# A change to a kernel

A Trainium2 kernel in Tile for eight cores. Each change is traced through the code before it is run; then its result is given, and at the end why.

## The inputs

From the reference program:

~~~python
D_MODEL = 1024
BATCH = 1
SEQ = 128
DEPTH = 1
DEC_BATCH = 1
DEC_SEQ = 1024
PAST_LEN = 128
GRID_W = 64
N_HEADS_A = 8
HEAD_K = 128
HEAD_V = 128
D_A = N_HEADS_A * HEAD_V
N_GROUPS_B = 4
GROUP_B = 128
D_B = N_GROUPS_B * GROUP_B
CHUNK = 32
EPS = 1e-6
SPLITS = (D_A, 2 * D_A, 3 * D_A, 4 * D_A, 5 * D_A, 5 * D_A + D_B, 5 * D_A + 2 * D_B,
          5 * D_A + 2 * D_B + D_MODEL)
D_IN = 5 * D_A + 2 * D_B + 2 * D_MODEL
kernel_name = "hgrn2_fnet_gated_diffusion_step"
_drawn_inputs = setup_float32
def setup_float32(seed: int = 0) -> dict:
    key = jax.random.key(0)
    ks = jax.random.split(key, 16)
    D = D_MODEL
    f32 = jnp.float32
    return {
        "x_prompt": jax.random.normal(ks[0], (BATCH, SEQ, D), f32),
        "x_sample": jax.random.normal(ks[1], (DEC_BATCH, DEC_SEQ, D), f32),
        "state_hgrn": 0.3 * jax.random.normal(ks[2], (DEC_BATCH, DEPTH, 2, N_HEADS_A, HEAD_K, HEAD_V), f32),
        "c": jax.random.normal(ks[3], (DEC_BATCH, D), f32),
        "c_ctx": jax.random.normal(ks[4], (D,), f32),
        "norm_w": 1.0 + 0.01 * jax.random.normal(ks[5], (DEPTH, D), f32),
        "w_ada": 0.5 * D ** -0.5 * jax.random.normal(ks[6], (DEPTH, D, 3 * D), f32),
        "b_ada": 0.02 * jax.random.normal(ks[7], (DEPTH, 3 * D), f32),
        "w_in": D ** -0.5 * jax.random.normal(ks[8], (DEPTH, D, D_IN), f32),
        "lb_raw": 0.5 * jax.random.normal(ks[9], (DEPTH, 2, D_A), f32),
        "gnorm_w": 1.0 + 0.01 * jax.random.normal(ks[10], (DEPTH, D_A), f32),
        "w_pa": D_A ** -0.5 * jax.random.normal(ks[11], (DEPTH, D_A, D), f32),
        "w_pb": D_B ** -0.5 * jax.random.normal(ks[12], (DEPTH, D_B, D), f32),
        "w_o": D ** -0.5 * jax.random.normal(ks[13], (DEPTH, D, D), f32),
        "final_norm_w": 1.0 + 0.01 * jax.random.normal(ks[14], (D,), f32),
    }
def setup_float32(seed=0):
    import zlib
    import numpy as np
    out = dict(_drawn_inputs(seed))
    spreads = {}
    factors = {'state_hgrn': 200.0, 'norm_w': 16.872, 'gnorm_w': 200.0, 'final_norm_w': 179.858}
    for name, (base, spread) in spreads.items():
        noise = np.random.default_rng([zlib.crc32(name.encode()), seed]).standard_normal(out[name].shape)
        drawn = base * np.exp(spread * noise) if base else spread * noise
        out[name] = __import__('jax').numpy.asarray(drawn.astype(out[name].dtype))
    for name, factor in factors.items():
        out[name] = (out[name] * factor).astype(out[name].dtype)
    return out
def setup_inputs():
    return {k: jnp.asarray(v).astype(jnp.bfloat16) for k, v in setup_float32(0).items()}
~~~

## The kernel

This version passes the check below. Lines that stand in the diff are not repeated here, as marked.

~~~python
import numpy as np
# ... lines 2 to 7 stand in the diff
AF = mybir.ActivationFunctionType
ALU = mybir.AluOpType
ALL = ("core_a", "core_b", "hbm")
EPS = 1e-6
T = 1152
NCH = 9
# ... lines 14 to 19 stand in the diff
        "gnorm_w": (None, ALL),
    }
def _tables():
    bf = ml_dtypes.bfloat16
    nf = 256
    freqs = 1.0 / (10000.0 ** (np.arange(nf, dtype=np.float64) / nf))
    def emb(n):
        a = np.arange(n, dtype=np.float64)[:, None] * freqs[None, :]
        return np.concatenate([np.sin(a), np.cos(a)], axis=-1).astype(bf)
    def dft(n, scale):
        j = np.arange(n)
        a = 2 * np.pi * ((j[:, None] * j[None, :]) % n) / n
        return (np.cos(a) * scale), (np.sin(a) * scale)
    cl, sl = dft(1024, 1 / 32.0)
    cp, sp = dft(128, 1 / np.sqrt(128.0))
    cc, sc = dft(128, 1 / np.sqrt(128.0))
    chan = np.concatenate(
        [cc.reshape(128, 2, 64), -sc.reshape(128, 2, 64)], axis=2
    ).transpose(1, 0, 2)
    s = np.arange(32)
    masks = np.zeros((6, 32, 32), np.uint8)
    masks[0] = np.eye(32)
    for i, m in enumerate((1, 2, 4, 8, 16)):
        same = (s[:, None] // (2 * m)) == (s[None, :] // (2 * m))
# ... lines 44 to 65 stand in the diff
    tab = {k: nc.inline_tensor(v, name="tab_" + k) for k, v in _tables().items()}
    y_prompt, y_sample, new_state = outs
    w_in = ins["w_in"]
    xs_d = ins["x_sample"]
    xp_d = ins["x_prompt"]
    from contextlib import ExitStack
    with ExitStack() as es:
        sb = es.enter_context(tc.sbuf_pool(name="sb", bufs=1))
# ... lines 74 to 154 stand in the diff
        nc.scalar.activation(csig[:], pc[:], AF.Sigmoid)
        csil = sb.tile([128, 8, 2], BF, name="csil")
        nc.vector.tensor_mul(
            csil[:].rearrange("p k v -> p v k"), csig[:].rearrange("p (v k) -> p v k", v=2), pc[:].rearrange("p (v k) -> p v k", v=2)
        )
        pm = bank([2, 384])
        for k in range(8):
            nc.tensor.matmul(pm[:], csil[:, k, :], wada[:, k, :], start=k == 0, stop=k == 7)
        mrow = sb.tile([2, 384], F32, name="mrow")
        nc.vector.tensor_add(mrow[:], pm[:], bada[:])
        mall = sb.tile([16, 384], F32, name="mall")
        with tc.collective(replica_groups=GROUPS, shared_outs=[mall[:]], sems=1) as cc:
            inc = cc.remote_dma_broadcast_einops(mall[:], mrow[:], remote_sem=cc.sems[0], repeat="R p c -> S (R p) c")
            cc.wait_inc(cc.sems[0], inc, acquire=[mall[:]])
        pmt = bank([128, 3, 16])
        for j in range(3):
            nc.tensor.transpose(pmt[:, j, :], mall[:, j * 128 : j * 128 + 128], identf[:])
        modt = sb.tile([128, 2, 24], F32, name="modt")
        for v in range(2):
            nc.vector.tensor_copy(
                modt[:, v, :].rearrange("p (r j) -> p j r", j=3), pmt[:].rearrange("p j (r v) -> p j r v", v=2)[:, :, :, v]
            )
        amul = sb.tile([128, 2, 8], F32, name="amul")
        for v in range(2):
# ... lines 179 to 224 stand in the diff
        qp_b = sb.tile([128, T], BF, name="qp_b")
        ksum = sb.tile([128, T], BF, name="ksum")
        za = sb.tile([128, T], BF, name="za")
# ... lines 228 to 296 stand in the diff
            kb_l, kb_r = lr(ks_b)
            if m <= 16:
                qc = wk.tile([128, T], BF, name="qc")
                kc = wk.tile([128, T], BF, name="kc")
                qc_l, qc_r = lr(qc)
                kc_l, kc_r = lr(kc)
                nc.vector.tensor_copy(qc_r, qf_r)
                nc.gpsimd.tensor_copy(qc_l, qb_l)
                nc.vector.tensor_copy(kc_l, kf_l)
                nc.scalar.copy(kc_r, kb_r)
                diag_level(li + 1, kc, qc)
            elif m == 32:
# ... lines 309 to 320 stand in the diff
            else:
# ... lines 322 to 337 stand in the diff
                        eng(
# ... lines 339 to 364 stand in the diff
                for n in range(nn):
                    nc.tensor.transpose(p[:, n, :], kk[:, (c0 + n) * 128 : (c0 + n) * 128 + 128], ident[:])
                nc.scalar.copy(kt[:, c0 : c0 + nn, :], p[:, 0:nn, :])
        stb = sb.tile([128, 2, 8, 128], BF, name="stb")
        stf = [s0[:, 0, :], s0[:, 1, :]]
# ... lines 370 to 376 stand in the diff
                n = st if d == 0 else 7 - st
# ... lines 378 to 433 stand in the diff
            p = bank([128, 512])
            for n in range(t0 // 128, (t0 + nn) // 128):
                o = p[:, n * 128 - t0 : n * 128 - t0 + 128]
                nc.tensor.matmul(o, vt[:, n, :], attf[:, n, :], start=True, stop=n == 8)
# ... lines 438 to 487 stand in the diff
            for d in range(nd):
                c0 = (d0 + d) * 128
                for k in range(8):
                    nc.tensor.matmul(po[:, d, :], wo[:, k, c0 : c0 + 128], mg[:, k, :], start=k == 0, stop=k == 7)
                q = d0 + d
                nc.vector.scalar_tensor_tensor(
                    z[:, q, 0:128], po[:, d, 0:128], modt[:, 0, 16 + q : 17 + q], xot[:, q, 0:128], op0=ALU.mult, op1=ALU.add
                )
                nc.vector.scalar_tensor_tensor(
                    z[:, q, 128:144], po[:, d, 128:144], modt[:, 1, 16 + q : 17 + q], xot[:, q, 128:144], op0=ALU.mult, op1=ALU.add
                )
        ys = cpool.tile([128, 1024], BF, name="ys")
        yp = cpool.tile([16, 1024], BF, name="yp")
        for (y, lo, n) in ((ys, 0, 128), (yp, 128, 16)):
            p = bank([128, 1024], BF)
            for k in range(8):
                nc.tensor.transpose(p[0:n, k * 128 : k * 128 + 128], z[:, k, lo : lo + n], ident[:])
            junk = wk.tile([128, 1024], BF, name="junk")
            s2 = wk.tile([128, 1], F32, name="s2")
            nc.scalar.activation(junk[0:n, :], p[0:n, :], AF.Square, accum_out=s2[0:n, :])
            s3 = wk.tile([128, 1], F32, name="s3")
            nc.vector.tensor_scalar(s3[0:n, :], s2[0:n, :], 1.0 / 1024, EPS, op0=ALU.mult, op1=ALU.add)
            nc.gpsimd.tensor_tensor(s3[0:n, :], s3[0:n, :], nhalf[0:n, 0:1], op=ALU.pow)
            nc.vector.scalar_tensor_tensor(y[:], p[0:n, :], s3[0:n, :], fnw[0:n, :], op0=ALU.mult, op1=ALU.mult)
        ysall = wpa
        ypall = wo[0:16]
        with tc.collective(replica_groups=GROUPS, shared_outs=[ysall[:], ypall], sems=2) as cc:
            i1 = cc.remote_dma_broadcast_einops(ysall[:], ys[:], remote_sem=cc.sems[0], repeat="R p f -> S p R f")
            i2 = cc.remote_dma_broadcast_einops(ypall, yp[:], remote_sem=cc.sems[1], repeat="R p f -> S p R f")
            cc.wait_inc(cc.sems[0], i1, acquire=[ysall[:]])
            cc.wait_inc(cc.sems[1], i2, acquire=[ypall])
        nc.sync.dma_start(out=y_sample[0].rearrange("(r p) f -> p r f", p=128), in_=ysall[:])
        nc.scalar.dma_start(out=y_prompt[0].rearrange("(r p) f -> p r f", p=16), in_=ypall)
~~~

## The check

Each version is built for the chip and then run in the instruction-level simulator with its race detector on. The run must end, and the outputs must be finite and agree with the reference within bounds. A version can fail by a data race, a semaphore race, a deadlock, NaN or inf, wrong values, a read of memory that it has not written, or a refusal by the build. The simulator fills memory that was never written with NaN and refuses most reads of bytes that still belong to an earlier tile. Tile gives a tile its slot at its first write; tiles of one tag take their slots in the order in which the code first writes them, while other ready work may be reordered; a deadlock over slots is found when the kernel is built. The race detector takes semaphore waits and drains, with what follows from them, as order. Queue order serves between TensorE's matmuls and transposes, except in the row-tile case below; on another engine it does not order a compute instruction's write after an earlier compute instruction's read, whatever the distance. It also counts as data races, when nothing orders them, two engines on one PSUM bank and 32-partition quadrant, reads included; two matmuls from different row tiles of one tiling mode into one bank and quadrant; and two Pool instructions in which different Q7 cores both read or both write the same 16 partitions, the cores being counted from each operand's start partition. A wait on an engine's compute instruction covers its earlier compute instructions. Most reads of SBUF or PSUM bytes last written under another tensor's name are refused, padding included.

## Change 1, to the kernel above

~~~diff
--- before.py
+++ after.py
@@ -2,6 +2,8 @@
 import ml_dtypes
 import concourse.bass as bass
 from concourse import mybir
+from concourse.libnrt import PhysicalAddress
+from concourse.replica_groups import get_dma_mask_from_physical, logical_to_physical_core_id
 BF = mybir.dt.bfloat16
 F32 = mybir.dt.float32
 U8 = mybir.dt.uint8
@@ -14,6 +16,7 @@
 GROUPS = [list(range(8))]
 def input_shard_spec():
     return {
+        "x_sample": (None, ALL, None),
         "w_ada": (None, None, ALL),
         "b_ada": (None, ALL),
         "state_hgrn": (None, None, None, ALL, None, None),
@@ -44,22 +47,50 @@
         diff = (s[:, None] // m) != (s[None, :] // m)
         masks[i + 1] = same & diff
     masks = np.tile(masks.transpose(1, 0, 2), (4, 1, 1))
-    sel = np.zeros((16, 16, 128), np.float32)
-    for r in range(16):
-        sel[r, r, :] = 1.0
+    chan = np.stack([np.concatenate([chan[e][64 * (1 - e) : 64 * (2 - e)], chan[e][64 * e : 64 * e + 64]]) for e in range(2)])
     fl = np.zeros((1024, 1040))
     fl[:, 0:513] = cl[:, 0:513]
     fl[:, 520:1032] = sl[:, 0:512]
     return {
         "posr": emb(16),
-        "posc": emb(64),
+        "posc": np.tile(emb(64), (2, 1)),
         "fl": fl.astype(bf),
         "cp": np.concatenate([cp, sp], axis=1).astype(bf),
         "chan": np.ascontiguousarray(chan).astype(bf),
         "masks": np.ascontiguousarray(masks),
+        "perm": np.eye(128)[:, [32 * (p % 4) + p // 4 for p in range(128)]].astype(bf),
         "ident": np.eye(128).astype(bf),
         "identf": np.eye(16).astype(np.float32),
     }
+def _arms(tc):
+    for arm in tc.SwitchCoreId([mybir.EngineType.Pool], n=128):
+        me = arm.logical % 8
+        phys = [logical_to_physical_core_id(arm.logical - me + r, arm.node_id_4, trn_type="TRN2") for r in range(8)]
+        yield me, [PhysicalAddress.from_phys(p) for p in phys], [get_dma_mask_from_physical(arm.pa.phys, p) for p in phys]
+def split_engines(me, legal):
+    free = 0xFFFF
+    masks = {}
+    for r in sorted(range(8), key=lambda r: (bin(legal[r]).count("1"), (r - me) % 8)):
+        got = [1 << e for e in range(16) if legal[r] & free & (1 << e)][:2]
+        assert len(got) == 2
+        masks[r] = sum(got)
+        free &= ~masks[r]
+    return masks
+def exchange(tc, cc, sem, pieces):
+    for me, pa, legal in _arms(tc):
+        masks = split_engines(me, legal)
+        cc.remote_dma_fused(
+            [
+                bass.RemoteDMATransfer(
+                    dma_engine_mask=masks[r],
+                    pieces=[
+                        ([bass.Src(src)], [bass.Dst(dst, rid=pa[r].rid, pnc=pa[r].pnc, write_sem=sem.sem)])
+                        for src, dst in pieces(me, r)
+                    ],
+                )
+                for r in range(8)
+            ]
+        )
 def kernel(tc, ins, outs):
     nc = tc.nc
     pid = nc.partition_id()
@@ -74,81 +105,95 @@
         wk = es.enter_context(tc.sbuf_pool(name="wk", bufs=2))
         pa_cm = tc.sbuf_pool(name="pa", bufs=1)
         ap_ = pa_cm.__enter__()
-        ps = es.enter_context(tc.psum_pool(name="ps", bufs=8))
-        def bank(shape, dt=F32):
-            return ps.tile(shape, dt, tag="b", name="bank")
-        ident = sb.tile([128, 128], BF, name="ident")
-        nc.scalar.dma_start(out=ident[:], in_=tab["ident"][:, :])
-        identf = sb.tile([16, 16], F32, name="identf")
-        nc.scalar.dma_start(out=identf[:], in_=tab["identf"][:, :])
+        px_cm = tc.sbuf_pool(name="px", bufs=1)
+        px = px_cm.__enter__()
+        ps = es.enter_context(tc.psum_pool(name="ps", bufs=4))
+        def bank(shape, dt=F32, tag="s"):
+            return ps.tile(shape, dt, tag=tag, name="bank")
+        xt = sb.tile([128, 1024], BF, name="xt")
+        nc.sync.dma_start(out=xt[:], in_=xs_d[0])
         cvec = sb.tile([16, 128], BF, name="cvec")
         nc.scalar.dma_start(out=cvec[0:8, :], in_=ins["c"][0, :].rearrange("(k p) -> k p", p=128))
         nc.scalar.dma_start(out=cvec[8:16, :], in_=ins["c_ctx"][:].rearrange("(k p) -> k p", p=128))
-        wada = ap_.tile([128, 8, 384], BF, name="wada")
-        nc.scalar.dma_start(out=wada[:], in_=ins["w_ada"][0].rearrange("(k p) m -> p k m", p=128))
-        bada = sb.tile([2, 384], BF, name="bada")
-        for v in range(2):
-            nc.scalar.dma_start(out=bada[v : v + 1, :], in_=ins["b_ada"][:, :])
+        ident = sb.tile([128, 128], BF, name="ident")
+        nc.scalar.dma_start(out=ident[:], in_=tab["ident"][:, :])
         posc = sb.tile([128, 512], BF, name="posc")
-        posr = ap_.tile([128, 8, 512], BF, name="posr")
+        nc.sync.dma_start(out=posc[:], in_=tab["posc"][:, :])
+        wada = px.tile([128, 8, 384], BF, name="wada")
+        nc.sync.dma_start(out=wada[:], in_=ins["w_ada"][0].rearrange("(k p) m -> p k m", p=128))
+        rown = px.tile([128, 512], BF, name="rown")
         for h in range(2):
-            nc.sync.dma_start(out=posc[h * 64 : h * 64 + 64, :], in_=tab["posc"][:, :])
-            nc.sync.dma_start(
-                out=posr[h * 64 : h * 64 + 64, :, :],
-                in_=tab["posr"][:, :].rearrange("(i h) f -> h i f", h=2)[h : h + 1].broadcast_to([64, 8, 512]),
-            )
-        xt = ap_.tile([128, 9, 1024], BF, name="xt")
-        for i in range(8):
-            nc.sync.dma_start(out=xt[:, i, :], in_=xs_d[0, i * 128 : i * 128 + 128, :])
-        nc.sync.dma_start(out=xt[:, 8, :], in_=xp_d[0])
-        def wseg(col, n, name):
-            t = ap_.tile([128, 8, n], BF, name=name)
-            nc.sync.dma_start(out=t[:], in_=w_in[0, :, bass.ds(col, n)].rearrange("(k p) c -> p k c", p=128))
-            return t
-        w_q = wseg(pid * 128, 128, "w_q")
-        w_ff = wseg(pid * 128 + 1024, 128, "w_ff")
-        w_fb = wseg(pid * 128 + 2048, 128, "w_fb")
-        w_v = wseg(pid * 128 + 3072, 128, "w_v")
-        w_za = wseg(pid * 128 + 4096, 128, "w_za")
-        w_u = wseg((pid // 2) * 128 + 5120, 128, "w_u")
-        w_zb = wseg(pid * 64 + 5632, 64, "w_zb")
-        w_ga = wseg(pid * 128 + 6144, 128, "w_ga")
-        w_gb = wseg(pid * 128 + 7168, 128, "w_gb")
-        def col128(src, n, name, dt=BF):
-            t = sb.tile([128, n], dt, name=name)
-            nc.scalar.dma_start(out=t[:], in_=src.rearrange("(k p) -> p k", p=128))
-            return t
-        nw_b = col128(ins["norm_w"][0, :], 8, "nw_b")
-        gn_b = sb.tile([128, 1], BF, name="gn_b")
-        nc.scalar.dma_start(out=gn_b[:], in_=ins["gnorm_w"][0, :].unsqueeze(1))
-        s0 = sb.tile([128, 2, 128], BF, name="s0")
-        nc.scalar.dma_start(out=s0[:], in_=ins["state_hgrn"][0, 0, :, 0].rearrange("d c v -> c d v"))
-        masks = sb.tile([128, 6, 32], U8, name="masks")
-        nc.scalar.dma_start(out=masks[:], in_=tab["masks"][:, :, :])
-        chan = sb.tile([128, 128], BF, name="chan")
-        nc.scalar.dma_start(out=chan[:], in_=tab["chan"][bass.ds(pid % 2, 1), :, :].rearrange("a p c -> p (a c)"))
-        cp = sb.tile([128, 256], BF, name="cp")
-        nc.scalar.dma_start(out=cp[:], in_=tab["cp"][:, :])
-        xown = sb.tile([128, 1024], BF, name="xown")
-        nc.scalar.dma_start(out=xown[:], in_=xs_d[0, bass.ds(pid * 128, 128), :])
-        xpown = sb.tile([16, 1024], BF, name="xpown")
-        nc.scalar.dma_start(out=xpown[:], in_=xp_d[0, bass.ds(pid * 16, 16), :])
-        rown = sb.tile([128, 512], BF, name="rown")
-        for h in range(2):
-            nc.scalar.dma_start(
+            nc.gpsimd.dma_start(
                 out=rown[h * 64 : h * 64 + 64, :],
                 in_=tab["posr"][bass.ds(pid * 2 + h, 1), :].broadcast_to([64, 512]),
             )
-        fl = ap_.tile([128, 8, 1040], BF, name="fl")
-        nc.sync.dma_start(out=fl[:], in_=tab["fl"][:, :].rearrange("(k p) c -> p k c", p=128))
-        fnw = sb.tile([128, 1024], BF, name="fnw")
-        nc.scalar.dma_start(out=fnw[:], in_=ins["final_norm_w"][:].unsqueeze(0).broadcast_to([128, 1024]))
+        xp = px.tile([128, 1024], BF, name="xp")
+        nc.sync.dma_start(out=xp[:], in_=xp_d[0])
+        bada = sb.tile([2, 384], BF, name="bada")
+        nc.scalar.dma_start(out=bada[:], in_=ins["b_ada"][:, :].broadcast_to([2, 384]))
+        identf = sb.tile([16, 16], F32, name="identf")
+        nc.scalar.dma_start(out=identf[:], in_=tab["identf"][:, :])
+        nw_b = sb.tile([128, 8], BF, name="nw_b")
+        nc.scalar.dma_start(out=nw_b[:], in_=ins["norm_w"][0, :].rearrange("(k p) -> p k", p=128))
+        def wseg(segs, name):
+            t = ap_.tile([128, 8, 128], BF, name=name)
+            c0 = 0
+            for col, n in segs:
+                nc.sync.dma_start(
+                    out=t[:, :, c0 : c0 + n], in_=w_in[0, :, bass.ds(col, n)].rearrange("(k p) c -> p k c", p=128)
+                )
+                c0 += n
+            return t
+        w_ff = wseg([(pid * 128 + 1024, 128)], "w_ff")
+        w_fb = wseg([(pid * 128 + 2048, 128)], "w_fb")
+        w_q = wseg([(pid * 128, 128)], "w_q")
+        w_uz = wseg([(pid * 64 + 5632, 64), (pid * 64 + 5120, 64)], "w_uz")
+        w_v = wseg([(pid * 128 + 3072, 128)], "w_v")
+        masks = sb.tile([128, 6, 32], U8, name="masks")
+        nc.sync.dma_start(out=masks[:], in_=tab["masks"][:, :, :])
+        perm = sb.tile([128, 128], BF, name="perm")
+        nc.sync.dma_start(out=perm[:], in_=tab["perm"][:, :])
+        w_ga = wseg([(pid * 128 + 6144, 128)], "w_ga")
+        w_gb = wseg([(pid * 128 + 7168, 128)], "w_gb")
+        chan = sb.tile([128, 128], BF, name="chan")
+        nc.sync.dma_start(out=chan[:], in_=tab["chan"][bass.ds(pid % 2, 1), :, :].rearrange("a p c -> p (a c)"))
+        cp = sb.tile([128, 256], BF, name="cp")
+        nc.sync.dma_start(out=cp[:], in_=tab["cp"][:, :])
+        w_za = wseg([(pid * 128 + 4096, 128)], "w_za")
+        s0 = sb.tile([128, 2, 128], BF, name="s0")
+        nc.sync.dma_start(out=s0[:], in_=ins["state_hgrn"][0, 0, :, 0].rearrange("d c v -> c d v"))
+        gn_b = sb.tile([128, 1], BF, name="gn_b")
+        nc.sync.dma_start(out=gn_b[:], in_=ins["gnorm_w"][0, :].unsqueeze(1))
+        wpb = sb.tile([128, 4, 1024], BF, name="wpb")
+        nc.sync.dma_start(out=wpb[:], in_=ins["w_pb"][0].rearrange("(k p) c -> p k c", p=128))
+        wpa = sb.tile([128, 8, 1024], BF, name="wpa")
+        nc.sync.dma_start(out=wpa[:], in_=ins["w_pa"][0].rearrange("(k p) c -> p k c", p=128))
         nhalf = sb.tile([128, 9], F32, name="nhalf")
         nc.vector.memset(nhalf[:], -0.5)
         onesm = sb.tile([128, 128], BF, name="onesm")
         nc.vector.memset(onesm[:], 1.0 / 128.0)
         epsc = sb.tile([128, 1], F32, name="epsc")
         nc.vector.memset(epsc[:], EPS)
+        def normed(x, name):
+            junk = wk.tile([128, 1024], BF, name="junk")
+            ss = sb.tile([128, 1], F32, name="ss_" + name)
+            nc.scalar.activation(junk[:], x[:], AF.Square, accum_out=ss[:])
+            rstd = sb.tile([128, 1], F32, name="rstd_" + name)
+            nc.vector.tensor_scalar(rstd[:], ss[:], 1.0 / 1024, EPS, op0=ALU.mult, op1=ALU.add)
+            nc.gpsimd.tensor_tensor(rstd[:], rstd[:], nhalf[:, 0:1], op=ALU.pow)
+            xn = wk.tile([128, 1024], BF, name="xn")
+            nc.vector.tensor_scalar(xn[:], x[:], rstd[:], None, op0=ALU.mult)
+            pt = bank([128, 8, 128], BF)
+            for k in range(8):
+                nc.tensor.transpose(pt[:, k, :], xn[:, k * 128 : k * 128 + 128], ident[:])
+            return pt
+        nc.vector.tensor_add(xt[:, 512:1024], xt[:, 512:1024], posc[:])
+        nc.vector.tensor_add(xt[:, 0:512], xt[:, 0:512], rown[:])
+        pt = normed(xt, "s")
+        xg = px.tile([128, 8, 128], BF, name="xg")
+        nc.vector.tensor_copy(xg[:, 0:4], pt[:, 0:4])
+        nc.scalar.copy(xg[:, 4:8], pt[:, 4:8])
+        xall = px.tile([128, 8, 8, 128], BF, name="xall")
         pc = bank([128, 16], BF)
         nc.tensor.transpose(pc[:], cvec[:], ident[0:16, 0:16])
         csig = sb.tile([128, 16], F32, name="csig")
@@ -179,46 +224,46 @@
             nc.vector.scalar_tensor_tensor(
                 amul[:, v, :], modt[:, v, 8:16], 1.0, nw_b[:], op0=ALU.add, op1=ALU.mult
             )
+        with tc.collective(replica_groups=GROUPS, shared_outs=[xall[:]], sems=1) as cc:
+            inc = cc.remote_dma_broadcast_einops(xall[:], xg[:], remote_sem=cc.sems[0], repeat="R p k t -> S p R k t")
+            cc.wait_inc(cc.sems[0], inc, acquire=[xall[:]])
         ht = sb.tile([128, 8, T], BF, name="ht")
-        ss = sb.tile([128, 9], F32, name="ss")
-        rstd = sb.tile([128, 9], F32, name="rstd")
-        xn = xt
-        def norm_tile(i):
-            if i < 8:
-                nc.vector.tensor_add(xt[:, i, 0:512], xt[:, i, 0:512], posr[:, i, :])
-                nc.vector.tensor_add(xt[:, i, 512:1024], xt[:, i, 512:1024], posc[:])
-            junk = wk.tile([128, 1024], BF, name="junk")
-            nc.scalar.activation(junk[:], xt[:, i, :], AF.Square, accum_out=ss[:, i : i + 1])
-            nc.vector.tensor_scalar(rstd[:, i : i + 1], ss[:, i : i + 1], 1.0 / 1024, EPS, op0=ALU.mult, op1=ALU.add)
-            nc.gpsimd.tensor_tensor(rstd[:, i : i + 1], rstd[:, i : i + 1], nhalf[:, 0:1], op=ALU.pow)
-            nc.vector.tensor_scalar(xn[:, i, :], xt[:, i, :], rstd[:, i : i + 1], None, op0=ALU.mult)
-        for g, tiles in enumerate(((0, 1, 2, 3), (4, 5, 6, 7), (8,))):
-            for i in tiles:
-                norm_tile(i)
-            v = 1 if g == 2 else 0
-            n = len(tiles) * 128
-            for k in range(8):
-                pt = bank([128, 512], BF)
-                for j, i in enumerate(tiles):
-                    nc.tensor.transpose(pt[:, j * 128 : j * 128 + 128], xn[:, i, k * 128 : k * 128 + 128], ident[:])
-                nc.vector.tensor_scalar(
-                    ht[:, k, tiles[0] * 128 : tiles[0] * 128 + n],
-                    pt[:, 0:n],
-                    amul[:, v, k : k + 1],
-                    modt[:, v, k : k + 1],
-                    op0=ALU.mult,
-                    op1=ALU.add,
-                )
+        pp = normed(xp, "p")
+        for k in range(8):
+            nc.vector.tensor_scalar(
+                ht[:, k, 1024:1152], pp[:, k, :], amul[:, 1, k : k + 1], modt[:, 1, k : k + 1], op0=ALU.mult, op1=ALU.add
+            )
+        for k in range(8):
+            nc.vector.tensor_scalar(
+                ht[:, k, 0:1024].rearrange("p (r t) -> p r t", t=128),
+                xall[:, :, k, :],
+                amul[:, 0, k : k + 1],
+                modt[:, 0, k : k + 1],
+                op0=ALU.mult,
+                op1=ALU.add,
+            )
+        px_cm.__exit__(None, None, None)
+        pf_cm = tc.sbuf_pool(name="pf", bufs=1, reuse_waits="tile")
+        pf = pf_cm.__enter__()
+        fl = pf.tile([128, 8, 1040], BF, name="fl")
+        nc.sync.dma_start(out=fl[:], in_=tab["fl"][:, :].rearrange("(k p) c -> p k c", p=128))
         spans = ((0, 512), (512, 512), (1024, 128))
-        def proj(w, m, evac):
+        def proj(w, evac, perm=False):
             for t0, n in spans:
-                p = bank([128, 512])
+                p = bank([128, 512], tag="p")
                 for k in range(8):
-                    nc.tensor.matmul(p[0:m, 0:n], w[:, k, :], ht[:, k, t0 : t0 + n], start=k == 0, stop=k == 7)
-                evac(p[0:m, 0:n], t0, n)
+                    r = ht[:, k, t0 : t0 + n]
+                    o = p[:, 0:n]
+                    if perm:
+                        r = r.rearrange("p (c j s) -> p c s j", j=4, s=32)
+                        o = o.rearrange("p (c s j) -> p c s j", j=4, s=32)
+                    nc.tensor.matmul(o, w[:, k, :], r, start=k == 0, stop=k == 7)
+                evac(p[:, 0:n], t0, n)
         qs = sb.tile([128, T], BF, name="qs")
         f_f = sb.tile([128, T], F32, name="f_f")
         f_b = sb.tile([128, T], F32, name="f_b")
+        g_f = sb.tile([128, T], BF, name="g_f")
+        g_b = sb.tile([128, T], BF, name="g_b")
         ks_f = sb.tile([128, T], BF, name="ks_f")
         ks_b = sb.tile([128, T], BF, name="ks_b")
         qp_f = sb.tile([128, T], BF, name="qp_f")
@@ -228,69 +273,119 @@
         zb = sb.tile([64, T], BF, name="zb")
         ut = sb.tile([128, T], BF, name="ut")
         vt = sb.tile([128, 9, 128], BF, name="vt")
-        a2a = sb.tile([128, 8, 4, 144], BF, name="a2a")
-        nc.gpsimd.memset(a2a[64:128, :, 3, :], 0.0)
-        def a2a_view(comp, t0, n, m=128):
+        vtp = sb.tile([128, 9, 128], BF, name="vtp")
+        ya = sb.tile([128, 8, 144], BF, name="ya")
+        yb = sb.tile([64, 8, 144], BF, name="yb")
+        gates = sb.tile([128, 8, 2, 144], BF, name="gates")
+        def by_token_owner(t, t0, n):
             if t0 >= 1024:
-                return a2a[0:m, :, comp, 128:144]
+                return t[:, :, 128:144]
             s = t0 // 128
-            return a2a[0:m, s : s + n // 128, comp, 0:128]
+            return t[:, s : s + n // 128, 0:128]
         def as3(ap, t0):
             return ap.rearrange("p (s t) -> p s t", t=16 if t0 >= 1024 else 128)
         def silu_evac(dst):
             def f(p, t0, n):
-                m = p.shape[0]
                 sg = wk.tile([128, 512], BF, name="sg")
-                nc.scalar.activation(sg[0:m, 0:n], p, AF.Sigmoid)
-                nc.vector.tensor_mul(dst[0:m, t0 : t0 + n], sg[0:m, 0:n], p)
+                nc.scalar.activation(sg[:, 0:n], p, AF.Sigmoid)
+                nc.vector.tensor_mul(dst[:, t0 : t0 + n], sg[:, 0:n], p)
             return f
-        def forget_evac(f_, k_):
+        def forget_evac(f_, g_, k_):
             def f(p, t0, n):
                 nc.scalar.activation(f_[:, t0 : t0 + n], p, AF.Sigmoid)
                 nc.scalar.activation(k_[:, t0 : t0 + n], p, AF.Sigmoid, scale=-1.0)
+                nc.gpsimd.tensor_copy(g_[:, t0 : t0 + n], f_[:, t0 : t0 + n])
             return f
         def gate_evac(comp):
             def f(p, t0, n):
-                nc.scalar.activation(a2a_view(comp, t0, n), as3(p, t0), AF.Sigmoid)
+                nc.scalar.activation(by_token_owner(gates[:, :, comp, :], t0, n), as3(p, t0), AF.Sigmoid)
             return f
-        def copy_evac(dst):
-            def f(p, t0, n):
-                nc.vector.tensor_copy(dst[:, t0 : t0 + n], p)
-            return f
-        proj(w_q, 128, silu_evac(qs))
-        proj(w_ff, 128, forget_evac(f_f, ks_f))
-        proj(w_fb, 128, forget_evac(f_b, ks_b))
-        for c0 in (0, 4, 8):
-            n = min(4, 9 - c0)
-            p = bank([128, 4, 128])
-            for j in range(n):
-                for k in range(8):
-                    nc.tensor.matmul(
-                        p[:, j, :], ht[:, k, (c0 + j) * 128 : (c0 + j) * 128 + 128], w_v[:, k, :], start=k == 0, stop=k == 7
+        def uz_evac(p, t0, n):
+            nc.scalar.copy(ut[64:128, t0 : t0 + n], p[64:128])
+            sg = wk.tile([128, 512], BF, name="sg")
+            nc.scalar.activation(sg[0:64, 0:n], p[0:64], AF.Sigmoid)
+            nc.vector.tensor_mul(zb[:, t0 : t0 + n], sg[0:64, 0:n], p[0:64])
+        proj(w_ff, forget_evac(f_f, g_f, ks_f), True)
+        proj(w_fb, forget_evac(f_b, g_b, ks_b), True)
+        proj(w_q, silu_evac(qs), True)
+        proj(w_uz, uz_evac)
+        with tc.collective(replica_groups=GROUPS, shared_outs=[ut[0:64]], sems=1) as cc:
+            for me, pa, legal in _arms(tc):
+                def to(r, mask, *src_dst):
+                    return bass.RemoteDMATransfer(
+                        dma_engine_mask=mask,
+                        srcs=[bass.Src(a) for a in src_dst[:1]],
+                        dsts=[bass.Dst(src_dst[1] if src_dst else None, rid=pa[r].rid, pnc=pa[r].pnc, write_sem=cc.sems[0].sem)],
                     )
-            nc.scalar.copy(vt[:, c0 : c0 + n, :], p[:, 0:n, :])
-        nc.vector.tensor_mul(qp_f[:], qs[:], f_f[:])
-        nc.vector.tensor_mul(qp_b[:], qs[:], f_b[:])
+                cc.remote_dma_fused([to(me ^ 1, legal[me ^ 1], ut[64:128], ut[0:64])])
+                engines = split_engines(me, legal)
+                cc.remote_dma_fused([to(r, engines[r]) for r in range(8) if r != me ^ 1])
+            cc.wait_inc(cc.sems[0], 30, acquire=[ut[0:64]])
+        def proj_v():
+            for c0 in (0, 4, 8):
+                n = min(4, 9 - c0)
+                p = bank([128, 4, 128], tag="p")
+                for j in range(n):
+                    for k in range(8):
+                        nc.tensor.matmul(
+                            p[:, j, :], ht[:, k, (c0 + j) * 128 : (c0 + j) * 128 + 128], w_v[:, k, :], start=k == 0, stop=k == 7
+                        )
+                nc.scalar.copy(vt[:, c0 : c0 + n, :], p[:, 0:n, :])
+                p = bank([128, 4, 128], tag="p")
+                nc.tensor.matmul(p[:, 0:n, :], perm[:], vt[:, c0 : c0 + n, :], start=True, stop=True)
+                nc.scalar.copy(vtp[:, c0 : c0 + n, :], p[:, 0:n, :])
+        nc.vector.tensor_mul(qp_f[:], qs[:], g_f[:])
+        nc.vector.tensor_mul(qp_b[:], qs[:], g_b[:])
         nc.vector.tensor_add(ksum[:], ks_f[:], ks_b[:])
         attd = sb.tile([128, 9, 32], BF, name="attd")
         attf = sb.tile([128, 9, 128], BF, name="attf")
         nc.gpsimd.memset(attd[:], 0.0)
+        def blk(t, n, j):
+            return t[:, n * 128 : n * 128 + 128].rearrange("p (s j) -> p j s", j=4)[:, j, :]
+        def half(t, n, j):
+            return t[:, n * 128 : n * 128 + 128].rearrange("p (s j) -> p j s", j=4)[:, 2 * j : 2 * j + 2, :]
+        def chunk(t, n):
+            return t[:, n * 128 : n * 128 + 128].rearrange("p (s j) -> p j s", j=4)
         def diag_level(idx, kk, qq):
             p = bank([128, 9, 32])
             for n in range(NCH):
                 for j in range(4):
-                    t0 = n * 128 + j * 32
-                    nc.tensor.matmul(
-                        p[j * 32 : j * 32 + 32, n, :], kk[:, t0 : t0 + 32], qq[:, t0 : t0 + 32], start=True, stop=True
-                    )
+                    nc.tensor.matmul(p[j * 32 : j * 32 + 32, n, :], blk(kk, n, j), blk(qq, n, j), start=True, stop=True)
             nc.vector.copy_predicated(attd[:], masks[:, idx, :].unsqueeze(1).broadcast_to([128, 9, 32]), p[:])
+        fill = [proj_v, lambda: proj(w_ga, gate_evac(0)), lambda: proj(w_gb, gate_evac(1))]
         diag_level(0, ksum, qs)
         tot_f, tot_b = f_f, f_b
+        tob_f, tob_b = g_f, g_b
         for li, m in enumerate((1, 2, 4, 8, 16, 32, 64)):
             nb = T // (2 * m)
-            def lr(t):
-                v = t[:].rearrange("p (b h m) -> p b h m", h=2, m=m)
-                return v[:, :, 0, :], v[:, :, 1, :]
+            if m <= 16:
+                nbh = 16 // m
+                def lr(t):
+                    v = t[:].rearrange("p (b h i j) -> p h b i j", h=2, i=m, j=4)
+                    return v[:, 0], v[:, 1]
+                def tv(t):
+                    v = t[:].rearrange("p (b h j) -> p h b j", h=2, j=4)
+                    return v[:, 0], v[:, 1]
+                def bc(a):
+                    return a.unsqueeze(2).broadcast_to([128, 9 * nbh, m, 4])
+            elif m == 32:
+                def lr(t):
+                    v = t[:].rearrange("p (n s c h) -> p h n s c", h=2, c=2, s=32)
+                    return v[:, 0], v[:, 1]
+                def tv(t):
+                    v = t[:].rearrange("p (n c h) -> p h n c", h=2, c=2)
+                    return v[:, 0], v[:, 1]
+                def bc(a):
+                    return a.unsqueeze(2).broadcast_to([128, 9, 32, 2])
+            else:
+                def lr(t):
+                    v = t[:].rearrange("p (n s h i) -> p h n s i", h=2, i=2, s=32)
+                    return v[:, 0], v[:, 1]
+                def tv(t):
+                    v = t[:].rearrange("p (n h) -> p h n", h=2)
+                    return v[:, 0], v[:, 1]
+                def bc(a):
+                    return a.unsqueeze(2).unsqueeze(3).broadcast_to([128, 9, 32, 2])
             qf_l, qf_r = lr(qp_f)
             qb_l, qb_r = lr(qp_b)
             kf_l, kf_r = lr(ks_f)
@@ -309,12 +404,8 @@
                 p32 = bank([128, 9, 32])
                 for n in range(NCH):
                     for j in range(4):
-                        s0_ = n * 128 + j * 32
-                        t0 = n * 128 + (j ^ 1) * 32
                         kk, qq = (ks_f, qp_f) if j % 2 == 0 else (ks_b, qp_b)
-                        nc.tensor.matmul(
-                            p32[j * 32 : j * 32 + 32, n, :], kk[:, s0_ : s0_ + 32], qq[:, t0 : t0 + 32], start=True, stop=True
-                        )
+                        nc.tensor.matmul(p32[j * 32 : j * 32 + 32, n, :], blk(kk, n, j), blk(qq, n, j ^ 1), start=True, stop=True)
                 for j in range(4):
                     eng = nc.scalar.copy if j % 2 else nc.vector.tensor_copy
                     eng(attf[j * 32 : j * 32 + 32, :, (j ^ 1) * 32 : (j ^ 1) * 32 + 32], p32[j * 32 : j * 32 + 32])
@@ -322,16 +413,10 @@
                 for n0, nn in ((0, 8), (8, 1)):
                     p64 = bank([128, 8, 64])
                     for n in range(n0, n0 + nn):
-                        for j in range(2):
-                            s0_ = n * 128 + j * 64
-                            t0 = n * 128 + (j ^ 1) * 64
-                            kk, qq = (ks_f, qp_f) if j == 0 else (ks_b, qp_b)
+                        for j in range(4):
+                            kk, qq = (ks_f, qp_f) if j < 2 else (ks_b, qp_b)
                             nc.tensor.matmul(
-                                p64[j * 64 : j * 64 + 64, n - n0, :],
-                                kk[:, s0_ : s0_ + 64],
-                                qq[:, t0 : t0 + 64],
-                                start=True,
-                                stop=True,
+                                p64[j * 32 : j * 32 + 32, n - n0, :], blk(kk, n, j), half(qq, n, 1 - j // 2), start=True, stop=True
                             )
                     for j in range(2):
                         eng = nc.scalar.copy if j % 2 else nc.vector.tensor_copy
@@ -339,26 +424,80 @@
                             attf[j * 64 : j * 64 + 64, n0 : n0 + nn, (j ^ 1) * 64 : (j ^ 1) * 64 + 64],
                             p64[j * 64 : j * 64 + 64, 0:nn],
                         )
-            def tv(t):
-                v = t[:].rearrange("p (b h) -> p b h", h=2)
-                return v[:, :, 0], v[:, :, 1]
             tf_l, tf_r = tv(tot_f)
             tb_l, tb_r = tv(tot_b)
-            def bc(a):
-                return a.unsqueeze(2).broadcast_to([128, nb, m])
-            nc.vector.tensor_mul(qf_r, qf_r, bc(tf_l))
-            nc.vector.tensor_mul(qb_l, qb_l, bc(tb_r))
-            nc.vector.tensor_mul(kf_l, kf_l, bc(tf_r))
-            nc.vector.tensor_mul(kb_r, kb_r, bc(tb_l))
+            hf_l, hf_r = tv(tob_f)
+            hb_l, hb_r = tv(tob_b)
+            nc.vector.tensor_mul(qf_r, qf_r, bc(hf_l))
+            nc.vector.tensor_mul(qb_l, qb_l, bc(hb_r))
+            nc.vector.tensor_mul(kf_l, kf_l, bc(hf_r))
+            nc.vector.tensor_mul(kb_r, kb_r, bc(hb_l))
             ntf = sb.tile([128, nb], F32, name=f"totf{m}")
             ntb = sb.tile([128, nb], F32, name=f"totb{m}")
-            nc.vector.tensor_mul(ntf[:], tf_l, tf_r)
-            nc.vector.tensor_mul(ntb[:], tb_l, tb_r)
+            nsh = lambda t: t[:] if m == 64 else t[:].rearrange("p (b j) -> p b j", j=4 if m <= 16 else 2)
+            nc.gpsimd.tensor_mul(nsh(ntf), tf_l, tf_r)
+            nc.gpsimd.tensor_mul(nsh(ntb), tb_l, tb_r)
             tot_f, tot_b = ntf, ntb
+            if m < 64:
+                tob_f = sb.tile([128, nb], BF, name=f"tobf{m}")
+                tob_b = sb.tile([128, nb], BF, name=f"tobb{m}")
+                nc.scalar.copy(tob_f[:], ntf[:])
+                nc.scalar.copy(tob_b[:], ntb[:])
+            if fill and m in (1, 4, 16):
+                fill.pop(0)()
         for j in range(4):
             nc.gpsimd.tensor_copy(attf[j * 32 : j * 32 + 32, :, j * 32 : j * 32 + 32], attd[j * 32 : j * 32 + 32])
-        kt_f = sb.tile([128, 9, 128], BF, name="kt_f")
-        kt_b = sb.tile([128, 9, 128], BF, name="kt_b")
+        uc = qs[:].rearrange("p (n c) -> p n c", c=128)
+        for c0 in (0, 4, 8):
+            n = min(4, 9 - c0)
+            p = bank([128, 4, 128], tag="p")
+            for j in range(n):
+                nc.tensor.matmul(p[:, j, :], ut[:, (c0 + j) * 128 : (c0 + j) * 128 + 128], chan[:], start=True, stop=True)
+            nc.vector.tensor_copy(uc[:, c0 : c0 + n, :], p[:, 0:n, :])
+        pe_ = bank([64, 512], tag="p")
+        po_ = bank([64, 512], tag="p")
+        p5 = bank([64, 129], tag="p")
+        for i in range(8):
+            st, sp = i == 0, i == 7
+            nc.tensor.matmul(pe_[:], uc[:, i, 0:64], fl[:, i, 0:512], start=st, stop=sp)
+            nc.tensor.matmul(po_[:], uc[:, i, 64:128], fl[:, i, 520:1032], start=st, stop=sp)
+            nc.tensor.matmul(p5[:, 128:129], uc[:, i, 0:64], fl[:, i, 512:513], start=st, stop=sp)
+        nc.tensor.matmul(p5[:, 0:128], uc[:, 8, 0:64], cp[:, 0:128], start=True, stop=False)
+        nc.tensor.matmul(p5[:, 0:128], uc[:, 8, 64:128], cp[:, 128:256], start=False, stop=True)
+        osb = pf.tile([64, 512], F32, name="osb")
+        nc.scalar.copy(osb[:], po_[:])
+        yf = ksum[0:64]
+        nc.vector.tensor_add(yf[:, 0:512], pe_[:], osb[:])
+        nc.vector.tensor_sub(yf[:, 513:1024], pe_[:, 511:0:-1], osb[:, 511:0:-1])
+        nc.scalar.copy(yf[:, 512:513], p5[:, 128:129])
+        nc.scalar.copy(yf[:, 1024:1152], p5[:, 0:128])
+        for t0, n in ((0, 1024), (1024, 128)):
+            nc.vector.tensor_mul(by_token_owner(yb, t0, n), as3(zb[:, t0 : t0 + n], t0), as3(yf[:, t0 : t0 + n], t0))
+        rcg = sb.tile([128, 8, 2, 144], BF, name="rcg")
+        rcb = sb.tile([128, 4, 144], BF, name="rcb")
+        with tc.collective(replica_groups=GROUPS, shared_outs=[rcg[:], rcb[:]], sems=1) as cc:
+            exchange(
+                tc,
+                cc,
+                cc.sems[0],
+                lambda me, r: [
+                    (gates[:, r], rcg[:, me]),
+                    (yb[:, r], rcb[64 * (me % 2) : 64 * (me % 2) + 64, me // 2]),
+                ],
+            )
+            cc.wait_inc(cc.sems[0], 16, acquire=[rcg[:], rcb[:]])
+        proj(w_za, silu_evac(za))
+        pf_cm.__exit__(None, None, None)
+        pa_cm.__exit__(None, None, None)
+        cpool = es.enter_context(tc.sbuf_pool(name="pc", bufs=1, reuse_waits="tile"))
+        wo = cpool.tile([128, 8, 1024], BF, name="wo")
+        nc.sync.dma_start(out=wo[:], in_=ins["w_o"][0].rearrange("(k p) c -> p k c", p=128))
+        xpown = cpool.tile([16, 1024], BF, name="xpown")
+        nc.sync.dma_start(out=xpown[:], in_=xp_d[0, bass.ds(pid * 16, 16), :])
+        fnw = cpool.tile([128, 1024], BF, name="fnw")
+        nc.sync.dma_start(out=fnw[:], in_=ins["final_norm_w"][:].unsqueeze(0).broadcast_to([128, 1024]))
+        kt_f = g_f[:].rearrange("p (n c) -> p n c", c=128)
+        kt_b = g_b[:].rearrange("p (n c) -> p n c", c=128)
         for kk, kt in ((ks_f, kt_f), (ks_b, kt_b)):
             for c0, nn in ((0, 8), (8, 1)):
                 p = bank([128, 8, 128], BF)
@@ -370,7 +509,7 @@
         newst = sb.tile([128, 2, 128], BF, name="newst")
         for d, kt in enumerate((kt_f, kt_b)):
             p = bank([128, 128])
-            nc.tensor.matmul(p[:], kt[:, 8, :], vt[:, 8, :], start=True, stop=True)
+            nc.tensor.matmul(p[:], kt[:, 8, :], vtp[:, 8, :], start=True, stop=True)
             nc.scalar.copy(newst[:, d, :], p[:])
         for st in range(7):
             for d, kt in enumerate((kt_f, kt_b)):
@@ -378,56 +517,11 @@
                 nxt = n + 1 if d == 0 else n - 1
                 tot = tot_f if d == 0 else tot_b
                 p = bank([128, 128])
-                nc.tensor.matmul(p[:], kt[:, n, :], vt[:, n, :], start=True, stop=True)
+                nc.tensor.matmul(p[:], kt[:, n, :], vtp[:, n, :], start=True, stop=True)
                 cur = wk.tile([128, 128], F32, name=f"st{d}")
                 nc.vector.scalar_tensor_tensor(cur[:], stf[d], tot[:, n : n + 1], p[:], op0=ALU.mult, op1=ALU.add)
                 nc.gpsimd.tensor_copy(stb[:, d, nxt, :], cur[:])
                 stf[d] = cur[:]
-        stall = sb.tile([128, 8, 2, 128], BF, name="stall")
-        with tc.collective(replica_groups=GROUPS, shared_outs=[stall[:]], sems=1) as cc:
-            inc = cc.remote_dma_broadcast_einops(stall[:], newst[:], remote_sem=cc.sems[0], repeat="R p d v -> S p R d v")
-            cc.wait_inc(cc.sems[0], inc, acquire=[stall[:]])
-        for d in range(2):
-            nc.sync.dma_start(out=new_state[0, 0, d].rearrange("h c v -> c h v"), in_=stall[:, :, d, :])
-        proj(w_za, 128, silu_evac(za))
-        proj(w_u, 128, copy_evac(ut))
-        proj(w_zb, 64, silu_evac(zb))
-        proj(w_ga, 128, gate_evac(1))
-        proj(w_gb, 128, gate_evac(2))
-        uc = sb.tile([128, 9, 128], BF, name="uc")
-        for c0 in (0, 4, 8):
-            n = min(4, 9 - c0)
-            p = bank([128, 4, 128])
-            for j in range(n):
-                nc.tensor.matmul(p[:, j, :], ut[:, (c0 + j) * 128 : (c0 + j) * 128 + 128], chan[:], start=True, stop=True)
-            nc.vector.tensor_copy(uc[:, c0 : c0 + n, :], p[:, 0:n, :])
-        pe_ = bank([64, 512])
-        po_ = bank([64, 512])
-        p5 = bank([64, 129])
-        for i in range(8):
-            st, sp = i == 0, i == 7
-            nc.tensor.matmul(pe_[:], uc[:, i, 0:64], fl[:, i, 0:512], start=st, stop=sp)
-            nc.tensor.matmul(po_[:], uc[:, i, 64:128], fl[:, i, 520:1032], start=st, stop=sp)
-            nc.tensor.matmul(p5[:, 128:129], uc[:, i, 0:64], fl[:, i, 512:513], start=st, stop=sp)
-        nc.tensor.matmul(p5[:, 0:128], uc[:, 8, 0:64], cp[:, 0:128], start=True, stop=False)
-        nc.tensor.matmul(p5[:, 0:128], uc[:, 8, 64:128], cp[:, 128:256], start=False, stop=True)
-        osb = ap_.tile([64, 512], F32, name="osb")
-        nc.scalar.copy(osb[:], po_[:])
-        yf = sb.tile([64, T], BF, name="yf")
-        nc.vector.tensor_add(yf[:, 0:512], pe_[:], osb[:])
-        nc.vector.tensor_sub(yf[:, 513:1024], pe_[:, 511:0:-1], osb[:, 511:0:-1])
-        nc.scalar.copy(yf[:, 512:513], p5[:, 128:129])
-        nc.scalar.copy(yf[:, 1024:1152], p5[:, 0:128])
-        for t0, n in ((0, 1024), (1024, 128)):
-            nc.vector.tensor_mul(a2a_view(3, t0, n, 64), as3(zb[:, t0 : t0 + n], t0), as3(yf[:, t0 : t0 + n], t0))
-        pa_cm.__exit__(None, None, None)
-        cpool = es.enter_context(tc.sbuf_pool(name="pc", bufs=1, reuse_waits="tile"))
-        wpa = cpool.tile([128, 8, 1024], BF, name="wpa")
-        nc.sync.dma_start(out=wpa[:], in_=ins["w_pa"][0].rearrange("(k p) c -> p k c", p=128))
-        wpb = cpool.tile([64, 8, 1024], BF, name="wpb")
-        nc.sync.dma_start(out=wpb[:], in_=ins["w_pb"][0].rearrange("(k p) c -> p k c", p=64))
-        wo = cpool.tile([128, 8, 1024], BF, name="wo")
-        nc.sync.dma_start(out=wo[:], in_=ins["w_o"][0].rearrange("(k p) c -> p k c", p=128))
         gn = sb.tile([128, 1], F32, name="gn")
         nc.vector.tensor_copy(gn[:], gn_b[:])
         for t0, nn in spans:
@@ -438,50 +532,57 @@
                 if n < 8:
                     sf = s0[:, 0, :] if n == 0 else stb[:, 0, n, :]
                     sbw = s0[:, 1, :] if n == 7 else stb[:, 1, n, :]
-                    nc.tensor.matmul(o, sf, qp_f[:, n * 128 : n * 128 + 128], start=False, stop=False)
-                    nc.tensor.matmul(o, sbw, qp_b[:, n * 128 : n * 128 + 128], start=False, stop=True)
-            sq = wk.tile([128, 512], BF, name="sq")
+                    nc.tensor.matmul(o, sf, chunk(qp_f, n), start=False, stop=False)
+                    nc.tensor.matmul(o, sbw, chunk(qp_b, n), start=False, stop=True)
+            sq = wk.tile([128, 512], BF, name="sg")
             nc.scalar.activation(sq[:, 0:nn], p[:, 0:nn], AF.Square)
             pq = bank([128, 512])
             nc.tensor.matmul(pq[:, 0:nn], onesm[:], sq[:, 0:nn], start=True, stop=True)
             r1 = wk.tile([128, 512], F32, name="r1")
             nc.scalar.activation(r1[:, 0:nn], pq[:, 0:nn], AF.Ln, bias=epsc[:])
-            r2 = wk.tile([128, 512], F32, name="r2")
+            r2 = r1
             nc.scalar.activation(r2[:, 0:nn], r1[:, 0:nn], AF.Exp, scale=-0.5)
             o1 = wk.tile([128, 512], BF, name="o1")
             nc.vector.scalar_tensor_tensor(o1[:, 0:nn], p[:, 0:nn], gn[:], r2[:, 0:nn], op0=ALU.mult, op1=ALU.mult)
-            nc.vector.tensor_mul(a2a_view(0, t0, nn), as3(o1[:, 0:nn], t0), as3(za[:, t0 : t0 + nn], t0))
-        rc = cpool.tile([128, 8, 4, 144], BF, name="rc")
-        with tc.collective(replica_groups=GROUPS, shared_outs=[rc[:]], sems=1) as cc:
-            inc = cc.remote_dma_broadcast_einops(rc[:], a2a[:], remote_sem=cc.sems[0], rearrange="R p S c t -> S p R c t")
-            cc.wait_inc(cc.sems[0], inc, acquire=[rc[:]])
-        nc.vector.tensor_add(xown[:, 0:512], xown[:, 0:512], rown[:])
-        nc.vector.tensor_add(xown[:, 512:1024], xown[:, 512:1024], posc[:])
+            nc.vector.tensor_mul(by_token_owner(ya, t0, nn), as3(o1[:, 0:nn], t0), as3(za[:, t0 : t0 + nn], t0))
         xot = cpool.tile([128, 8, 144], BF, name="xot")
         p = bank([128, 8, 128], BF)
         for k in range(8):
-            nc.tensor.transpose(p[:, k, :], xown[:, k * 128 : k * 128 + 128], ident[:])
+            nc.tensor.transpose(p[:, k, :], xt[:, k * 128 : k * 128 + 128], ident[:])
         nc.scalar.copy(xot[:, :, 0:128], p[:])
         p = bank([128, 8, 16], BF)
         for k in range(8):
             nc.tensor.transpose(p[:, k, :], xpown[:, k * 128 : k * 128 + 128], ident[0:16, 0:16])
         nc.scalar.copy(xot[:, :, 128:144], p[:])
+        rca = sb.tile([128, 8, 144], BF, name="rca")
+        with tc.collective(replica_groups=GROUPS, shared_outs=[rca[:]], sems=1) as cc:
+            exchange(tc, cc, cc.sems[0], lambda me, r: [(ya[:, r], rca[:, me])])
+            cc.wait_inc(cc.sems[0], 16, acquire=[rca[:]])
+        stall = sb.tile([128, 8, 2, 128], BF, name="stall")
+        with tc.collective(replica_groups=GROUPS, shared_outs=[stall[:]], sems=1) as cc:
+            inc = cc.remote_dma_broadcast_einops(stall[:], newst[:], remote_sem=cc.sems[0], repeat="R p d v -> S p R d v")
+            cc.wait_inc(cc.sems[0], inc, acquire=[stall[:]])
+        for d in range(2):
+            nc.sync.dma_start(out=new_state[0, 0, d].rearrange("h c v -> c h v"), in_=stall[:, :, d, :])
         mg = cpool.tile([128, 8, 144], BF, name="mg")
+        m2 = cpool.tile([128, 8, 144], BF, name="m2")
         batches = ((0, 3), (3, 3), (6, 2))
         for d0, nd in batches:
+            pb = bank([128, 3, 144], tag="p")
+            for d in range(nd):
+                c0 = (d0 + d) * 128
+                for k in range(4):
+                    nc.tensor.matmul(pb[:, d, :], wpb[:, k, c0 : c0 + 128], rcb[:, k, :], start=k == 0, stop=k == 3)
+            nc.vector.tensor_mul(m2[:, d0 : d0 + nd], rcg[:, d0 : d0 + nd, 1, :], pb[:, 0:nd])
+        for d0, nd in batches:
             pa = bank([128, 3, 144])
-            pb = bank([128, 3, 144])
             for d in range(nd):
                 c0 = (d0 + d) * 128
                 for k in range(8):
-                    nc.tensor.matmul(pa[:, d, :], wpa[:, k, c0 : c0 + 128], rc[:, k, 0, :], start=k == 0, stop=k == 7)
-                for k in range(8):
-                    nc.tensor.matmul(pb[:, d, :], wpb[:, k, c0 : c0 + 128], rc[0:64, k, 3, :], start=k == 0, stop=k == 7)
+                    nc.tensor.matmul(pa[:, d, :], wpa[:, k, c0 : c0 + 128], rca[:, k, :], start=k == 0, stop=k == 7)
             m1 = wk.tile([128, 3, 144], BF, name="m1")
-            m2 = wk.tile([128, 3, 144], BF, name="m2")
-            nc.vector.tensor_mul(m1[:, 0:nd], rc[:, d0 : d0 + nd, 1, :], pa[:, 0:nd])
-            nc.vector.tensor_mul(m2[:, 0:nd], rc[:, d0 : d0 + nd, 2, :], pb[:, 0:nd])
-            nc.vector.tensor_add(mg[:, d0 : d0 + nd, :], m1[:, 0:nd], m2[:, 0:nd])
+            nc.vector.tensor_mul(m1[:, 0:nd], rcg[:, d0 : d0 + nd, 0, :], pa[:, 0:nd])
+            nc.vector.tensor_add(mg[:, d0 : d0 + nd, :], m1[:, 0:nd], m2[:, d0 : d0 + nd])
         z = cpool.tile([128, 8, 144], BF, name="z")
         for d0, nd in batches:
             po = bank([128, 3, 144])
~~~

### Trace

1. The hunks in order.
 - Imports; `x_sample` is sharded to [1,128,1024] per core.
 - Tables: `sel` goes, `chan` gets its rows swapped, `posc` is tiled to 128 rows, `perm` is new. Helpers `_arms`, `split_engines` and `exchange` are new.
 - Loads: pools `px` and later `pf`; PSUM tags "s" and "p" with 4 slots each; weights loaded on sync; `wpa` and `wpb` move to `sb`.
 - `normed` replaces the norm over nine tiles; `xg` is broadcast into `xall`; `ht` is built from `xall` and `pp`.
 - `proj` gains a permuted token order; `g_f`/`g_b` are bf16 copies; the `ut` halves are swapped between pairs with count 30; `vtp` is new.
 - Level views, the `tob` tiles and Pool totals; `fill` inside the loop; the DFT moves earlier, on `qs` and `ksum`; `rcg`/`rcb` are exchanged with count 16.
 - `kt` lies in `g_f`/`g_b`; the state uses `vtp`; outputs read `chunk`; `rca` is exchanged with count 16; the gated sums are split.

2. PSUM: 2 tags x 4 slots x 2 KiB = 8 banks. Largest tiles: [128,8,128] bf16 = 2048 B, [128,512] f32 = 2048 B, [128,9,32] f32 = 1152 B. Are more than four of a tag held at once? The DFT holds `pe_`, `po_`, `p5` in "p"; the output loop holds `p` and `pq` in "s"; `pp` is held while `amul` is awaited, but `pc`, `pm` and `pmt` stand earlier in code. Four suffice.

3. SBUF peak, in bytes per partition. `sb`: loads and constants to `identf`..`gn_b` 6208, `wpb`+`wpa` 24576, small tiles to `amul` about 3904, `ht` 18432: 53120. `qs` 2304, `f_` 9216, `g_` 4608, `ks` 4608, `qp` 4608, then `ksum za zb ut vt vtp ya yb` 18432: 96896. `gates` 4608, `attd`+`attf` 2880: 104384. `tot` 2 x about 4600, `tob` 2 x about 2300: near 118200. `stb`, `newst` 4608; `rcg rcb rca stall` 12160; `gn` 32: near 135000. `wk`, doubled: `junk` 2048, `xn` 2048, `sg` 1024, `qc`+`kc` 4608, `st0`+`st1` 1024, `r1` 2048, `o1` 1024, `m1` 864, small 64 = 14752 x 2 = 29504: 164504. `pa`: eight of 2048 = 16384: 180888. `px`: 6144+1024+2048+2048+16384 = 27648: 208536. The Trainium skill's SBUF page leaves 224 - 16, about 208 KiB. The margin is about 4.4 KB, and 32-byte padding is already in the small tiles. The `pf` phase is smaller (18688), and `pc` needs about 33800 on 164504. It fits, narrowly.

4. Input path. `xt` is `xs_d[0]`, the core's own 128 tokens. Token t has column t%64, so `np.tile(emb(64),(2,1))` is right; `rown` holds rows pid*2+h. `xg[p,k,t]` goes to `xall[p,R,k,t]`; `ht[:, k, 0:1024]` split as (r t) reads `xall[:, :, k, :]`, shape [128,8,128] on both sides. `xot` transposes `xt` after the position add, because `normed` writes `xn` apart. Right.

5. Is `fl` written over `xg` while it is still being sent? `px` is exited and `pf` opens in its place with `reuse_waits="tile"`. `fl` (16640 B) covers `xg` at offset 9216. The releases depend on all accessors of a tile, and the broadcast is an accessor of `xg[:]`. How it signals the sender is not printed; nothing shows the release dropping it. This remains the residual risk.

6. Permutation. `r` is `(c j s) -> c s j`, `o` is `(c s j)`: position s*4+j of a 128-block holds token j*32+s. `perm` column p has its one in row 32*(p%4)+p//4, so `perm.T @ vt` puts token j*32+s at row s*4+j. `kt` has rows in that same order, and the state matmuls use `vtp`. `attf` stays natural and uses `vt`. Consistent.

7. Levels. m=1: `lr` gives [128,144,1,4], `tv` of 1152 gives [128,144,4], `bc` gives [128,144,1,4]; nb=576 = 144*4 in `nsh`. m=16: nbh=1, [128,9,16,4]; totals 144 split as (9,2,4); ntf 36. m=32: totals 36 as (n 9, c 2, h 2), data (n s c h) with position s*4+c*2+h: block parity h, right; ntf 18 as (9,2). m=64: totals 18 as (n h), data (n s h i), `bc` [128,9,32,2], ntf 9. Three free dims at most. `tob` is made for m<64, and at m=1 `g_f` serves, written in `forget_evac` from `f_`.

8. Cross blocks. `blk(kk,n,j)` picks 32 columns at step 4. m=32: keys j, queries j^1. m=64: key blocks 0,1 use `half(qq,n,1)`, blocks 2,3 use `half(qq,n,0)`, in j,s order, 64 columns into quadrant j. The evacuation takes [64:128] into columns 0:64. Each output sits in one quadrant with all 128 rows contracted, so there is no second row tile. Groups are start and stop in one. The rhs has two free dims against one in the output; counts match at 64 and, with `chunk`, at 128. No printed rule asks for equal rank.

9. `w_uz`: rows 0:64 are zb columns, rows 64:128 are own u columns pid*64. `ut[0:64]` comes from the partner. Even core: chan rows 64:128 then 0:64; odd core: 0:64 then 64:128. Both match partner-first order. Count: partner 16 engines if `legal` is full, plus seven others (self included) at 2 = 30. Whether `legal[me ^ 1]` has 16 bits lies in an imported function, and 30 presumes it does.

10. `exchange`: each core receives from 8 senders, 2 engines each, 16. For the `rcg`/`rcb` call two pieces share one transfer, and both destinations name `sem.sem`. Does each piece increment? If so, 32 would arrive and 16 would be too early. The Trainium skill says each engine's last descriptor posts the +1; the pieces sit in one `RemoteDMATransfer` with one mask, so one +1 per engine fits. Not decidable further from the lines. Destinations: `rcg[:, me]`, and `rcb[64*(me%2).., me//2]`, which is row me*64+p of `w_pb` in k=4 form. Both right.

11. Reused tiles. `uc` is `qs`: its last readers are `qp_*` and `diag_level(0, ksum, qs)`, earlier in code. `yf` is `ksum[0:64]`: last read by that same level 0. `kt_f` is `g_f`, last read at m=1. These are same-name tiles, so the framework sees the dependence. `ysall = wpa`, now in `sb`: read by the `pa` matmuls before the final collective, whose peers wait for ready signals.

12. Engines. The new Pool work on `g_` from `f_` and on `ntf` from totals is in SBUF only, all starting at partition 0, so there the cores keep their own partitions. The removed `a2a` memset has no reader left, since `yb` has 64 rows, all sent. ACT writes `ut[64:128]` from PSUM [64:128]. Vector takes `sg[0:64]` with `p[0:64]`. `xg` from `pt` by vector and ACT shares a bank, which Tile serializes. In-place `r2 = r1` is elementwise on one engine.

13. Gates: `w_ga` is comp 0 and meets `pa`; `w_gb` is comp 1 and meets `pb`. All of `rcg`, `rcb`, `rca` columns are filled (128+16). `fill` runs all three entries at m=1, 4, 16, before `attf` times `vt` and before the exchange.

14. Weighing: no traced index, bank or byte count fails. The riskiest new access is the read of `rcg`/`rcb` after `cc.wait_inc(cc.sems[0], 16, ...)`, closed by 8 senders x 2 engines; next come the reuse of `xg` and the count 30. bf16 factors cost some precision, spread over seven levels. The forecast is that the check is met.

Verdict before the run: it passes the check (chance of passing: 75 in 100).

### Result

The version passed the check.

## Why change 1 passed

A near version deadlocked:

~~~text
concourse.bass_interp.DeadlockException: Deadlock detected!
 Core 5 deadlocked waiting for Sem104 (collective_3_88), sem=16 is_ge 32 in instruction I-4607
 Core 5 deadlocked waiting for Sem104 (collective_3_88), sem=16 is_ge 32 in instruction I-4612
~~~

From that version to this one:

~~~diff
--- before.py
+++ after.py
@@ -486,5 +486,5 @@
                 ],
             )
-            cc.wait_inc(cc.sems[0], 32, acquire=[rcg[:], rcb[:]])
+            cc.wait_inc(cc.sems[0], 16, acquire=[rcg[:], rcb[:]])
         proj(w_za, silu_evac(za))
         pf_cm.__exit__(None, None, None)
~~~

The easiest place to break is the count in `cc.wait_inc(cc.sems[0], 16, acquire=[rcg[:], rcb[:]])`, because each transfer there carries two pieces, one for `rcg` and one for `rcb`, and both name the same `write_sem=sem.sem`.

In `exchange`, each core builds one `RemoteDMATransfer` per receiver, and `split_engines` gives each a mask of two engines (`assert len(got) == 2`). Every receiver is therefore the target of 8 transfers, its own included. The message shows the semaphore standing at 16, which is 8 x 2: one increment per engine of a transfer, not one per piece. This fits the Trainium skill's statement on DMA semaphores that each participating engine's last descriptor posts the +1, though that page speaks of ordinary DMAs.

The near version differs only in announcing 32, as if each piece counted. `wait_inc` itself executes nothing; later reads of the acquired buffers wait for the announced count, and so does the kernel's end. The message has I-4607 and I-4612 on core 5 waiting for 32 with `sem=16`. They are likely consumers of `rcg` or `rcb`, such as the `pb` matmuls and the `m2` product; the message does not name them. No further increment comes. With 16, the wait is met exactly when all 8 transfers have landed.

On a chip. No chip run of this version is shown, and a pass in the simulator leaves that open.

The trace in hindsight. Step 10 decided it: 8 senders times 2 engines is 16, and one +1 per engine. It left the per-piece question "Not decidable further"; the near run's `sem=16` settles it.

Step 7 is false in "totals 144 split as (9,2,4)": at m=16 the totals come from m=8 and number 1152/16 = 72, which is 9 x 2 x 4.

Step 3 is false in "208536": with the padding it claims, the totals and `tob` tiles take 9280 + 4672 bytes, the sum is 208672, and the margin is about 4.2 KB.

Step 9 presumed a full `legal[me ^ 1]`; the pass is consistent with 16 + 7 x 2 = 30. Step 5 rested on unprinted signalling to the sender, and step 11 on unprinted ready signals; the simulator reported no fault there.

To carry over. When several pieces that name the same `write_sem` are put into one fused remote transfer, check the announced count as the engines in each mask summed over the transfers received, and do not multiply it by the number of pieces.
